# A change to a kernel

A Trainium2 kernel in raw Bass. Each change is traced through the code before it is run; then its result is given, and at the end why.

## The inputs

From the reference program:

~~~python
D_MODEL = 1024
BATCH = 1
SEQ = 1024
DEPTH = 1
DEC_BATCH = 8
DEC_SEQ = 8
PAST_LEN = 2048
PAGE_SIZE = 128
H_ATT = 8
DH_ATT = 64
H_IDX = 8
D_IDX = 64
TOPK_MAX = 256
Q_BLOCK = 128
LRU_W = 512
LRU_BLOCKS = 8
LRU_BS = LRU_W // LRU_BLOCKS
CONV_W = 4
LRU_C = 8.0
H_MEM = 4
DH_MEM = 128
N_MEM = 256
D_FF = 2816
N_BRANCH = 3
EPS = 1e-6
IN_SIZES = (H_ATT * DH_ATT, H_ATT * DH_ATT, H_ATT * DH_ATT, H_IDX * D_IDX, D_IDX, H_IDX,
            LRU_W, LRU_W, H_MEM * DH_MEM, N_BRANCH * D_MODEL)
D_IN = sum(IN_SIZES)
kernel_name = "hybrid_dsa_rglru_memxattn_macaron_step"
~~~

The reference program's inputs, by name, type and shape:

~~~text
x_prompt: float32 [1, 1024, 1024]
x_sample: float32 [8, 8, 1024]
cache_k: float32 [1, 160, 128, 8, 64]
cache_v: float32 [1, 160, 128, 8, 64]
cache_kidx: float32 [1, 160, 128, 64]
page_table: int32 [8, 16]
cache_mem_k: float32 [1, 8, 256, 4, 128]
cache_mem_v: float32 [1, 8, 256, 4, 128]
state_conv: float32 [1, 8, 3, 512]
state_h: float32 [1, 8, 512]
mem_prompt: float32 [1, 256, 1024]
norm_ffn1_g: float32 [1, 1024]
w_ffn1_in: float32 [1, 1024, 5632]
w_ffn1_out: float32 [1, 2816, 1024]
norm_mix_g: float32 [1, 1024]
w_in: float32 [1, 1024, 6728]
q_norm_g: float32 [1, 64]
k_norm_g: float32 [1, 64]
w_attn_o: float32 [1, 512, 1024]
conv_w: float32 [1, 4, 512]
conv_b: float32 [1, 512]
lru_wa: float32 [1, 8, 64, 64]
lru_ba: float32 [1, 512]
lru_wi: float32 [1, 8, 64, 64]
lru_bi: float32 [1, 512]
lru_lambda: float32 [1, 512]
w_lru_o: float32 [1, 512, 1024]
norm_mem_g: float32 [1, 1024]
w_mem_kv: float32 [1, 1024, 1024]
mem_q_norm_g: float32 [1, 128]
mem_k_norm_g: float32 [1, 128]
w_mem_o: float32 [1, 512, 1024]
w_out: float32 [1, 1024, 1024]
norm_ffn2_g: float32 [1, 1024]
w_ffn2_in: float32 [1, 1024, 5632]
w_ffn2_out: float32 [1, 2816, 1024]
~~~

## The kernel

This version passes the check below. Parts that the changes do not touch are left out, as marked.

~~~python
from contextlib import ExitStack, contextmanager
import numpy as np
import concourse.bass as bass
from concourse import mybir
F32 = mybir.dt.float32
F32R = mybir.dt.float32r
BF16 = mybir.dt.bfloat16
I32 = mybir.dt.int32
ALU = mybir.AluOpType
ACT = mybir.ActivationFunctionType
AX = mybir.AxisListType
P = 128
# ... lines 13 to 16 left out
NT = SEQ + NS
D = 1024
KT = D // P
# ... lines 20 to 29 left out
N_MEM = 256
# ... lines 31 to 36 left out
CH = [(0, 364), (364, 362), (726, 362)]
CW = 364
# ... lines 39 to 51 left out
    def at(self, name, shape, dt, offset):
        self.n += 1
        return self.nc.alloc_sbuf_tensor_at(f"{name}_{self.n}", shape, dt, offset=offset)
# ... lines 55 to 57 left out
    def sem(name):
        given.append(nc.alloc_semaphore(name=name))
        return given[-1]
# ... lines 61 to 63 left out
AT_H = 16512
AT_W = AT_H + 2 * KT * NT * 4
AT_C = AT_W + 9 * 4096
AT_X = AT_C + 4096
AT_A = AT_X + KT * NT * 4
# ... lines 69 to 72 left out
        for sem, value in job["needs"]:
# ... lines 74 to 76 left out
        at = 0
# ... lines 78 to 90 left out
        self.bank, self.x, self.chunks, self.gain, self.ones, self.hi, self.lo = bank, x, chunks, gain, ones, hi, lo
# ... lines 92 to 97 left out
        self.high, self.low, self.eps_set = sem(f"high{tag}"), sem(f"low{tag}"), sem(f"eps_set{tag}")
# ... lines 99 to 108 left out
        for c, (t0, w) in enumerate(self.chunks):
            act.activation(self.rs[:, t0:t0 + w], self.bank[c][:, 0:w], ACT.Sqrt, bias=self.eps[:, 0:1],
                           scale=1.0 / D).then_inc(self.rooted, 1)
        for n, t0, w, k in self.steps():
# ... lines 113 to 123 left out
        for n, t0, w, k in self.steps():
# ... lines 125 to 134 left out
        for n, t0, w, k in self.steps():
# ... lines 136 to 138 left out
def products(pe, out, w_hi, w_lo, a_hi, a_lo, ks, start, stop, flip=False):
    n = len(ks)
    for i, (kw, ka) in enumerate(ks):
        for j, (w, a) in enumerate(((w_hi, a_hi), (w_hi, a_lo), (w_lo, a_hi))):
            left, right = (a(ka), w(kw)) if flip else (w(kw), a(ka))
            mm = pe.matmul(out, left, right, start=(start and i == 0 and j == 0),
                           stop=(stop and i == n - 1 and j == 2))
    return mm
def ffn(nc, sem, mem, bank, norm, x, h_hi, h_lo, raw, w_hi, w_lo, w_in, w_out, tag):
# ... lines 148 to 152 left out
    loaded = [sem(f"unit_loaded{i}{tag}") for i in range(3)]
    high = sem(f"unit_high{tag}")
    low = sem(f"unit_low{tag}")
# ... lines 156 to 175 left out
    with nc.Block() as block:
        @block.sync
        def _(sp):
            with sp.Fori(0, G) as i:
                for u in range(6):
                    sp.wait_ge(low, i * 6 + u + 1)
                    dst = raw[:, u % 3, :]
                    dst = dst.rearrange("p (k n) -> p k n", k=KT) if u < 4 else \
                        dst.rearrange("p (a n) -> p a n", a=1)
                    sp.dma_start(dst, src(i, u)).then_inc(loaded[u % 3], 16)
        @block.gpsimd
        def _(pool):
            def low_part(i, u):
                pool.wait_ge(high, i * 6 + u + 1)
                pool.tensor_tensor(w_lo[:, u % 3, :], raw[:, u % 3, :], w_hi[:, u % 3, :].bitcast(F32),
                                   ALU.subtract).then_inc(low, 1)
            pool.sem_inc(low, RING)
            low_part(0, 0)
            low_part(0, 1)
            norm.on_pool(pool)
            with pool.Fori(0, G - 1) as i:
                for u in range(2, 6):
                    low_part(i, u)
                for u in range(2):
                    low_part(i + 1, u)
            for u in range(2, 6):
                low_part(G - 1, u)
# ... lines 203 to 235 left out
        def high_part(act, i, u, first=False):
            if u in (1, 2):
                act.wait_ge(out_ready, i * XC + XC)
            elif u in (3, 5):
                act.wait_ge(gate_ready, i * 6 + (3 if u == 3 else 6))
            elif u == 4:
                act.wait_ge(up_ready, i * 6 + 3)
            elif not first:
                act.wait_ge(up_ready, i * 6)
            act.wait_ge(loaded[u % 3], i * 32 + 16 * (u // 3 + 1))
            act.copy(w_hi[:, u % 3, :], raw[:, u % 3, :]).then_inc(high, 1)
# ... lines 247 to 262 left out
        def _(act):
            act.sem_inc(silu_done, RING)
            norm.squares(act)
            high_part(act, 0, 0, True)
            high_part(act, 0, 1)
            norm.roots(act)
            with act.Fori(0, G - 1) as i:
                act_round(act, i, False)
            act_round(act, G - 1, True)
# ... lines 272 to 303 left out
def decoder_step(nc, I, O):
    ctx = ExitStack()
    with ctx:
        mem = Memory(nc)
        bank_t = ctx.enter_context(nc.psum_tensor("bank", [P, 8, 512], F32))
        bank = [bank_t[:, b, :] for b in range(8)]
        h_hi = mem.at("h_hi", [P, KT, NT], F32R, AT_H)
        h_lo = mem.at("h_lo", [P, KT, NT], F32R, AT_H + KT * NT * 4)
        raw = mem.at("raw", [P, 3, 1024], F32, AT_W)
        w_hi = mem.at("w_hi", [P, 3, 1024], F32R, AT_W + 3 * 4096)
        w_lo = mem.at("w_lo", [P, 3, 1024], F32R, AT_W + 6 * 4096)
# ... lines 315 to 329 left out
        def dram(name, shape):
            return nc.dram_tensor(name, shape, F32, kind="Internal").ap()
        x_kept = dram("x_kept", (P, KT, NT))
        scratch = {name: dram(f"kept_{name}", (n, P, NT)) for name, n in
# ... lines 334 to 352 left out
        with phase(nc) as sem:
            mem_hi, mem_lo = memory_input(nc, sem, mem, bank, ident, ones, column, I)
            mk = MemoryKeys(sem, mem, bank, ident, ones, column, raw, w_hi, w_lo, mem_hi, mem_lo, mkT, mv, I, O)
            recurrence(nc, sem, mem, bank, ident, column, mk, I, O, scratch)
        with phase(nc) as sem:
            head_norms(nc, sem, mem, bank, ident, ones, ones_half, column, qT, kT, qmT, O, scratch)
        with phase(nc) as sem:
            attention(nc, sem, mem, bank, bank_t, ident, ident16, qT, kT, qmT, mkT, mv, bias, bias_s, rep, I, O)
        with phase(nc) as sem:
            merge(nc, sem, mem, bank, x, raw, w_hi, w_lo, qT, qmT, x_kept, I, scratch)
# ... lines 363 to 365 left out
def setup(nc, sem, mem, bank, x, ident, ones, ones_half, ident16, par, misc, I):
# ... lines 367 to 389 left out
    for t, (t0, w) in enumerate(TT):
        for half in range(2):
# ... lines 392 to 396 left out
    with nc.Block() as block:
        @block.sync
        def _(sp):
            for r, n, src in params:
                sp.dma_start(prow[r:r + n, :], src).then_inc(rows_loaded, 16)
            for name, key in (("gq", "q_norm_g"), ("gk", "k_norm_g")):
                for half in range(2):
                    sp.dma_start(prow[ROWS[name]:ROWS[name] + 1, half * DH:(half + 1) * DH],
                                 I[key]).then_inc(rows_loaded, 16)
        @block.gpsimd
        def _(pool):
            pool.memset(ident[:, :], 0.0).then_inc(cleared, 1)
            pool.memset(ident16[:, :], 0.0).then_inc(cleared, 1)
            pool.memset(ones[:, :], 1.0).then_inc(made, 1)
            pool.wait_ge(cleared, 2)
            for m in (ident, ident16):
                pool.affine_select(out=m[:, :], in_=m[:, :], compare_op=ALU.not_equal, fill=1.0, base=0,
                                   pattern=[[-1, P]], channel_multiplier=1).then_inc(made, 1)
            pool.memset(cb[:, :], 0.0).then_inc(cleared, 1)
            pool.memset(cb16[:, :], 0.0).then_inc(cleared, 1)
            pool.memset(b8[:, :], 1.0).then_inc(cleared, 1)
            pool.wait_ge(cleared, 5)
            for m, fill in ((cb, BARRED), (cb16, BIG)):
                pool.affine_select(out=m[:, :], in_=m[:, :], compare_op=ALU.is_ge, fill=fill, base=0,
                                   pattern=[[-1, P]], channel_multiplier=1)
            b8v = b8[:, :]
            pool.affine_select(out=b8v, in_=b8v, compare_op=ALU.is_ge, fill=0.0, base=0,
                               pattern=[[-8, DEC_B], [0, DEC_T]], channel_multiplier=1).then_inc(boxed, 1)
            pool.wait_ge(boxed, 1)
            pool.affine_select(out=b8v, in_=b8v, compare_op=ALU.is_ge, fill=0.0, base=7,
                               pattern=[[8, DEC_B], [0, DEC_T]], channel_multiplier=-1).then_inc(boxed, 1)
            pool.wait_ge(boxed, 2)
            pool.affine_select(out=u8[:, :], in_=b8v, compare_op=ALU.is_gt, fill=0.0, base=0,
                               pattern=[[1, NS]], channel_multiplier=-1).then_inc(boxed, 1)
        @block.tensor
        def _(pe):
            transposes_pe(pe, nc, jobs, ident, bank, None, evicted, turned)
        @block.scalar
        def _(act):
            for t, (t0, w) in enumerate(TT):
                act.dma_start(xin[0:w, t, :], x_rows[t] if t < 8 else s_rows).then_inc(x_loaded[t], 16)
            transposes_evict(act, act.copy, jobs, 0, bank, turned, evicted)
        @block.vector
        def _(dve):
            dve.memset(ones_half[:, :], 0.0).then_inc(zeroed, 1)
            dve.wait_ge(zeroed, 1)
            dve.memset(ones_half[0:DH, 0:DH], 1.0).then_inc(made, 1)
            dve.memset(ones_half[DH:P, DH:P], 1.0).then_inc(made, 1)
            dve.wait_ge(boxed, 3)
            dve.wait_ge(made, 5)
            dve.tensor_copy(misc["spread"][DH:DH + H, :].rearrange("p (h t) -> p h t", h=H),
                            ident[DH:DH + H, DH:DH + H].unsqueeze(2).to_broadcast([H, H, DEC_T]))
            dve.tensor_reduce(t8[:, :], ident[0:NS, 0:NS].rearrange("p (b t) -> p t b", b=DEC_B), AX.X, ALU.add)
            dve.tensor_reduce(cb8[:, :], u8[:, :].rearrange("p (b t) -> p t b", b=DEC_B), AX.X,
                              ALU.add).then_inc(zeroed, 1)
            dve.wait_ge(zeroed, 2)
            dve.tensor_scalar(cb8[:, :], cb8[:, :], BARRED, None, ALU.mult)
            transposes_evict(dve, dve.tensor_copy, jobs, 1, bank, turned, evicted)
# ... lines 455 to 466 left out
        def _(pe):
            transposes_pe(pe, nc, jobs, ident, bank, None, evicted, turned)
        @block.scalar
        def _(act):
            transposes_evict(act, act.copy, jobs, 0, bank, turned, evicted)
        @block.vector
        def _(dve):
            transposes_evict(dve, dve.tensor_copy, jobs, 1, bank, turned, evicted)
        @block.sync
        def _(sp):
            for t, (t0, w) in enumerate(TT):
                sp.wait_ge(evicted[0], t + 1)
                sp.wait_ge(evicted[1], t + 1)
                sp.dma_start(y_rows[t] if t < 8 else s_rows, rows[0:w, t, :]).then_inc(written, 16)
            sp.wait_ge(written, 16 * len(TT))
# ... lines 482 to 504 left out
def mixing_inputs(nc, sem, mem, bank, norm, x, x_kept, h_hi, h_lo, raw, w_hi, w_lo, ident, I, O, scratch, bias, bias_s, rep, misc):
# ... lines 506 to 511 left out
    N = len(units)
    first_free = [n for n, (kind, _, _) in enumerate(units) if kind not in ("kw", "qi")][0]
    staged = [n for n in range(N) if n >= first_free]
    at = AT_X
# ... lines 516 to 538 left out
    loaded = [sem(f"mix_loaded{i}") for i in range(3)]
    high, low = sem("mix_high"), sem("mix_low")
    ready = sem("mix_ready")
# ... lines 542 to 557 left out
        kind, j, _ = units[n]
# ... lines 559 to 573 left out
    with nc.Block() as block:
        @block.sync
        def _(sp):
            sp.dma_start(x_kept, x[:, :, :]).then_inc(kept, 16)
# ... lines 578 to 580 left out
            for n in range(N + 3):
                if n < N:
                    if n >= 3:
                        sp.wait_ge(low, n - 2)
                    sp.dma_start(raw[:, n % 3, :].rearrange("p (k c) -> p k c", k=KT),
                                 w_in[:, :, units[n][2]:units[n][2] + P]).then_inc(loaded[n % 3], 16)
# ... lines 587 to 611 left out
        def _(pool):
# ... lines 613 to 625 left out
            for n in range(N):
# ... lines 627 to 629 left out
                pool.wait_ge(high, n + 1)
                pool.tensor_tensor(w_lo[:, n % 3, :], raw[:, n % 3, :], w_hi[:, n % 3, :].bitcast(F32),
                                   ALU.subtract).then_inc(low, 1)
# ... lines 633 to 641 left out
        def _(pe):
# ... lines 643 to 711 left out
            for n, (kind, j, _) in enumerate(units):
                pe.wait_ge(low, n + 1)
                hi = lambda k, n=n: w_hi[:, n % 3, k * P:(k + 1) * P]
                lo = lambda k, n=n: w_lo[:, n % 3, k * P:(k + 1) * P]
                for c, (t0, w) in enumerate(CH):
                    q = 3 * n + c
                    if n == 0:
                        pe.wait_ge(norm.low, KT * (c + 1))
# ... lines 720 to 724 left out
                    mm.then_inc(ready, 1)
# ... lines 726 to 750 left out
        def _(act):
            def high_part(n):
                act.wait_ge(loaded[n % 3], 16 * (n // 3 + 1))
                if n >= 3:
                    act.wait_ge(ready, 3 * (n - 2))
                act.copy(w_hi[:, n % 3, :], raw[:, n % 3, :]).then_inc(high, 1)
# ... lines 757 to 768 left out
            act.wait_ge(norm.low, KT * len(CH))
            act.wait_ge(kept, 16)
            for n, (kind, j, _) in enumerate(units):
                if n + 2 < N:
                    high_part(n + 2)
                for c, (t0, w) in enumerate(CH):
                    q = 3 * n + c
                    act.wait_ge(ready, q + 1)
# ... lines 777 to 786 left out
                    if f == ACT.Copy:
                        act.copy(dst, src).then_inc(evicted, 1)
                    else:
                        act.activation(dst, src, f).then_inc(evicted, 1)
                    if n == 1 and c == 0:
                        for t, (a, rows) in enumerate(TT):
                            act.wait_ge(kw_turned, t + 1)
                            act.copy(kw_rows[0:rows, t, :], bank[3 + t % 4][0:rows, 0:DH + H]).then_inc(kw_copied, 1)
# ... lines 795 to 802 left out
                    if 0 <= s - 2 <= ix.sample_jobs and (s - 2) % DEC_B == DEC_B - 1 or s - 2 == ix.sample_jobs:
# ... lines 804 to 806 left out
                        act.copy(S_s[:, c4 * 512:c4 * 512 + w4], bank[5][0:NS, 0:w4]).then_inc(s_evicted, 1)
# ... lines 808 to 823 left out
        def _(dve):
# ... lines 825 to 829 left out
            dve.wait_ge(norm.low, KT * len(CH))
# ... lines 831 to 901 left out
def head_norms(nc, sem, mem, bank, ident, ones, ones_half, column, qT, kT, qmT, O, scratch):
    tiles = [("k", j) for j in range(4)] + [("q", j) for j in range(4)] + [("qm", j) for j in range(4)]
    N = len(tiles)
# ... lines 905 to 913 left out
    loaded = [sem(f"head_loaded{n}") for n in range(N)]
# ... lines 915 to 919 left out
    with nc.Block() as block:
        @block.sync
        def _(sp):
            for n, (kind, j) in enumerate(tiles):
                sp.dma_start(place[kind][:, j, :], scratch[kind][j]).then_inc(loaded[n], 16)
            kp = O["new_k_prompt"][0, 0].rearrange("(t p) h d -> p t (h d)", p=P)
            ks = O["new_k_sample"][0].rearrange("b t h d -> (b t) (h d)")
            for j in range(4):
                sp.wait_ge(evicted, 3 * (j + 1))
                sp.dma_start(kp[:, :, j * P:(j + 1) * P], rows[:, j % 2, 0:8, :]).then_inc(stored[j % 2], 16)
                sp.dma_start(ks[:, j * P:(j + 1) * P], rows[0:NS, j % 2, 8, :]).then_inc(stored[j % 2], 16)
            for s in range(2):
                sp.wait_ge(stored[s], 64)
        @block.scalar
        def _(act):
            for n, (kind, j) in enumerate(tiles):
                act.wait_ge(loaded[n], 16)
                if n >= 2:
                    act.wait_ge(summed, n - 1)
                act.activation(sq[:, n % 2, :], place[kind][:, j, :], ACT.Square).then_inc(squared, 1)
            act.wait_ge(summed, N)
            act.wait_ge(set_up, SETS)
            for c, (t0, w) in enumerate(CH):
                act.activation(rs[:, t0:t0 + w], bank[c][0:R, 0:w], ACT.Sqrt, bias=eps[:, 0:1]).then_inc(rooted, 1)
            for j in range(4):
                if j >= 2:
                    act.wait_ge(stored[j % 2], 32)
                for g, (a, b) in enumerate(V_TILES):
                    act.wait_ge(turned, 3 * j + g + 1)
                    r = P if g < 2 else NS
                    act.copy(rows[0:r, j % 2, a:b, :], bank[6 + (3 * j + g) % 2][0:r, 0:(b - a) * P].rearrange(
                        "p (t c) -> p t c", c=P)).then_inc(evicted, 1)
# ... lines 952 to 1010 left out
def recurrence(nc, sem, mem, bank, ident, column, mk, I, O, scratch):
    at = AT_A
# ... lines 1013 to 1027 left out
    at = AT_H + 8 * 4096
# ... lines 1029 to 1031 left out
    at = AT_X + 8192
# ... lines 1033 to 1038 left out
    x_in = [sem("lx_in0"), sem("lx_in1")]
# ... lines 1040 to 1045 left out
    conv_done, gates, gated, powers, rooted, y_done, y_out = (sem("conv_done"), sem("lru_gates"), sem("lru_gated"),
# ... lines 1047 to 1050 left out
    with nc.Block() as block:
        @block.sync
        def _(sp):
# ... lines 1054 to 1058 left out
            sp.dma_start(state[:, :], I["state_conv"][0].rearrange("b s c -> (b s) c")).then_inc(state_in, 16)
            for j in range(LT + 2):
                if j < LT:
                    if j >= 2:
                        sp.wait_ge(x_used, j - 1)
                    sp.dma_start(xp[:, j % 2, 3:XP], scratch["lx"][j][:, 0:SEQ]).then_inc(x_in[j % 2], 16)
                    sp.dma_start(xs[:, j % 2, :, 3:3 + DEC_T], scratch["lx"][j][:, SEQ:NT].rearrange(
                        "p (b t) -> p b t", b=DEC_B)).then_inc(x_in[j % 2], 16)
                if 1 <= j <= LT:
                    if j >= 3:
                        sp.wait_ge(y_done, j - 2)
                    sp.dma_start(gl[:, (j - 1) % 2, :], scratch["lg"][j - 1]).then_inc(gl_in[(j - 1) % 2], 16)
                if j >= 2:
                    sp.wait_ge(y_done, j - 1)
                    sp.dma_start(scratch["y"][j - 2], hh[:, :]).then_inc(y_out, 16)
# ... lines 1074 to 1082 left out
        def _(pool):
            for n in range(3):
                mk.load(pool, n)
            for n in range(mk.N):
                mk.split_low(pool, n)
                if n + 3 < mk.N:
                    mk.load(pool, n + 3)
        @block.tensor
        def _(pe):
# ... lines 1092 to 1096 left out
            for j in range(LT):
                pe.wait_ge(conv_done, j + 1)
                if j >= 1:
                    pe.wait_ge(gated, 6 * j)
                for g in range(2):
                    for c, (t0, w) in enumerate(CH):
                        pe.matmul(bank[3 * g + c][:, 0:w], wab[:, g, j, :], conv2[:, j % 2, t0:t0 + w], start=True,
                                  stop=True).then_inc(gates, 1)
# ... lines 1105 to 1110 left out
            pe.wait_ge(gated, 6 * LT)
            mk.turn(pe)
            pe.wait_ge(y_done, LT)
            pe.wait_ge(mk.copied, mk.N)
# ... lines 1115 to 1118 left out
        def _(act):
# ... lines 1120 to 1123 left out
            for j in range(LT + 1):
                if j < LT:
# ... lines 1126 to 1128 left out
                    for g, (dst, b) in enumerate(((r, "ba"), (ig, "bi"))):
                        for c, (t0, w) in enumerate(CH):
                            act.wait_ge(gates, 6 * j + 3 * g + c + 1)
                            act.activation(dst[:, t0:t0 + w], bank[3 * g + c][:, 0:w], ACT.Sigmoid,
                                           bias=column(b, j)).then_inc(gated, 1)
                    act.wait_ge(lam, 2)
                    act.wait_ge(gated, 6 * j + 6)
# ... lines 1136 to 1141 left out
                if j < LT:
                    for n in (2 * j, 2 * j + 1):
                        if n + 2 < mk.N:
                            mk.split_high(act, n + 2)
                        mk.copy(act, n)
# ... lines 1147 to 1152 left out
            act.copy(tails[:, :], bank[6][0:36, :]).then_inc(tail_copied, 1)
        @block.vector
        def _(dve):
# ... lines 1156 to 1166 left out
            def convolve(j):
# ... lines 1168 to 1170 left out
                dve.wait_ge(x_in[s], 32 * (j // 2 + 1))
# ... lines 1172 to 1190 left out
            def inputs(j):
                r, ig, a, th, conv = (t[:, j % 2, :] for t in (r2, ig2, a2, th2, conv2))
                dve.wait_ge(gated, 6 * j + 6)
# ... lines 1194 to 1248 left out
def memory_input(nc, sem, mem, bank, ident, ones, column, I):
    at = AT_H
    m_in = mem.at("m_in", [P, 2, D], F32, at)
    mT = mem.at("mT", [P, KT, N_MEM], F32, at + 8192)
    m_hi = mem.at("m_hi", [P, KT, N_MEM], F32R, at + 16384)
    m_lo = mem.at("m_lo", [P, KT, N_MEM], F32R, at + 24576)
    m_loaded, turned = sem("m_loaded"), sem("m_turned")
    evicted = [sem("m_evicted0"), sem("m_evicted1")]
    jobs = [dict(src=[m_in[:, t, (4 * half + q) * P:(4 * half + q + 1) * P] for q in range(4)],
                 dst=mT[:, 4 * half:4 * half + 4, t * P:(t + 1) * P],
                 psum=lambda b: b.rearrange("p (q n) -> p q n", q=4), needs=[(m_loaded, 16)])
            for t in range(2) for half in range(2)]
    with nc.Block() as block:
        @block.sync
        def _(sp):
            sp.dma_start(m_in[:, :, :], I["mem_prompt"][0].rearrange("(t p) d -> p t d", p=P)).then_inc(m_loaded, 16)
        @block.tensor
        def _(pe):
            transposes_pe(pe, nc, jobs, ident, bank, None, evicted, turned)
        @block.scalar
        def _(act):
            transposes_evict(act, act.copy, jobs, 0, bank, turned, evicted)
        @block.vector
        def _(dve):
            transposes_evict(dve, dve.tensor_copy, jobs, 1, bank, turned, evicted)
    norm = Norm(sem, mem, bank, mT, N_MEM, [(0, N_MEM)], column("g_mem", 0, KT), ones, m_hi, m_lo, "_mem", at + 32768)
    with nc.Block() as block:
        @block.tensor
        def _(pe):
            norm.on_pe(pe)
        @block.scalar
        def _(act):
            norm.squares(act)
            norm.roots(act)
        @block.vector
        def _(dve):
            norm.on_dve(dve)
        @block.gpsimd
        def _(pool):
            norm.on_pool(pool)
    return m_hi, m_lo
class MemoryKeys:
    def __init__(self, sem, mem, bank, ident, ones, column, raw, w_hi, w_lo, m_hi, m_lo, mkT, mv, I, O):
        self.bank, self.ident, self.ones, self.column = bank, ident, ones, column
        self.raw, self.w_hi, self.w_lo, self.m_hi, self.m_lo = raw, w_hi, w_lo, m_hi, m_lo
        self.mkT, self.mv, self.I, self.O = mkT, mv, I, O
        self.sq = mem.at("mk_sq", [P, 4, N_MEM], F32, AT_H)
        self.rs = mem.at("mk_rs", [P, 4, N_MEM], F32, AT_H + 4096)
        self.rows = mem.at("mk_rows", [P, 2, 512], F32, AT_H + 8192)
        self.eps = mem.at("mk_eps", [P, 1], F32, AT_H + 12288)
        self.loaded = [sem(f"mkv_loaded{i}") for i in range(3)]
        self.high, self.low, self.ready, self.copied = (sem("mkv_high"), sem("mkv_low"), sem("mkv_ready"),
# ... lines 1301 to 1305 left out
        self.N = 8
    def load(self, pool, n):
        w = self.I["w_mem_kv"][0].rearrange("(k p) n -> p k n", p=P)
        if n >= 3:
            pool.wait_ge(self.low, n - 2)
        pool.dma_start(self.raw[:, n % 3, :].rearrange("p (k c) -> p k c", k=KT),
                       w[:, :, n * P:(n + 1) * P]).then_inc(self.loaded[n % 3], 16)
    def split_low(self, pool, n):
        pool.wait_ge(self.high, n + 1)
        pool.tensor_tensor(self.w_lo[:, n % 3, :], self.raw[:, n % 3, :], self.w_hi[:, n % 3, :].bitcast(F32),
                           ALU.subtract).then_inc(self.low, 1)
    def split_high(self, act, n):
        act.wait_ge(self.loaded[n % 3], 16 * (n // 3 + 1))
        if n >= 3:
            act.wait_ge(self.ready, n - 2)
        act.copy(self.w_hi[:, n % 3, :], self.raw[:, n % 3, :]).then_inc(self.high, 1)
    def multiply(self, pe, n):
        pe.wait_ge(self.low, n + 1)
# ... lines 1324 to 1327 left out
        hi = lambda k: self.w_hi[:, n % 3, k * P:(k + 1) * P]
        lo = lambda k: self.w_lo[:, n % 3, k * P:(k + 1) * P]
        ks = [(k, k) for k in range(KT)]
        out = self.bank[6 + n % 2]
        if n < 4:
            mm = products(pe, out[:, 0:N_MEM], hi, lo, lambda k: self.m_hi[:, k, :], lambda k: self.m_lo[:, k, :],
                          ks, True, True)
        else:
            for t in range(2):
                mm = products(pe, out[:, t * P:(t + 1) * P], hi, lo, lambda k: self.m_hi[:, k, t * P:(t + 1) * P],
                              lambda k: self.m_lo[:, k, t * P:(t + 1) * P], ks, True, True, flip=True)
        mm.then_inc(self.ready, 1)
    def copy(self, act, n):
        act.wait_ge(self.ready, n + 1)
        if n < 4:
            act.copy(self.mkT[:, n, :], self.bank[6 + n % 2][:, 0:N_MEM]).then_inc(self.copied, 1)
        else:
            act.copy(self.mv[:, :, (n - 4) * P:(n - 3) * P],
                     self.bank[6 + n % 2][:, 0:2 * P].rearrange("p (t c) -> p t c", t=2)).then_inc(self.copied, 1)
# ... lines 1347 to 1376 left out
    def copy_rows(self, act):
        for t in range(2):
            act.wait_ge(self.k_turned, t + 1)
            act.copy(self.rows[:, t, :], self.bank[4 + t][:, :]).then_inc(self.k_copied, 1)
    def store(self, sp):
        sp.wait_ge(self.copied, self.N)
# ... lines 1383 to 1434 left out
def attention(nc, sem, mem, bank, bank_t, ident, ident16, qT, kT, qmT, mkT, mv, bias, bias_s, rep, I, O):
    jobs, plan = attention_plan()
    at = AT_X + 8192
# ... lines 1438 to 1444 left out
    kt4 = mem.at("kt4", [P, 2, 4, 512], F32, AT_H + 12 * NT * 4)
# ... lines 1446 to 1482 left out
    for entry, _ in plan:
# ... lines 1484 to 1494 left out
    def evict(eng, copy, me, entry, turn):
# ... lines 1496 to 1500 left out
        if kind == "turn":
# ... lines 1502 to 1504 left out
            copy(pt[:, g:g + w, :], b[:, 0:w * P].rearrange("p (g n) -> p g n", n=P)).then_inc(evicted[me], 1)
        elif kind == "oturn":
# ... lines 1507 to 1509 left out
            copy(dst[:, :, i * P:(i + 1) * P], b.rearrange("p (g n) -> p g n", g=4)).then_inc(evicted[me], 1)
        elif kind == "kt":
# ... lines 1512 to 1522 left out
            copy(dst, b.rearrange("p (g n) -> p g n", g=4)).then_inc(evicted[me], 1)
        elif kind == "pt":
# ... lines 1525 to 1527 left out
            if g < 2:
                copy(pts[:, 8 * g:8 * g + 8, :], b.rearrange("p (g n) -> p g n", n=NS)).then_inc(evicted[me], 1)
            else:
                copy(pts[0:DEC_T, PAGES, :], b[0:DEC_T, 0:NS]).then_inc(evicted[me], 1)
        elif kind == "mpt":
            if entry[1] >= 1:
                eng.wait_ge(used5, use_of[("mpv", entry[1] - 1)] + 1)
            copy(ptm[:, :, :], b[:, 0:64].rearrange("p (g n) -> p g n", g=2)).then_inc(evicted[me], 1)
        elif kind == "ot":
            b_ = entry[1]
            for e in range(2):
                r, at = slice(e * DH, (e + 1) * DH), SEQ + 8 * b_
                src = b[r, 0:96].rearrange("p (j c) -> p j c", c=32)[:, :, 8 * e:8 * e + DEC_T]
                copy(qT[r, 0:3, at:at + 8], src)
                ins = copy(qT[r, 3, at:at + 8], b[r, 112 + 8 * e:120 + 8 * e])
            ins.then_inc(evicted[me], 1)
        elif kind == "mot":
            b_ = entry[1]
            src = b[:, 0:160].rearrange("p (j c) -> p j c", c=40)[:, :, 0:DEC_T]
            copy(qmT[:, :, SEQ + 8 * b_:SEQ + 8 * b_ + 8], src).then_inc(evicted[me], 1)
    with nc.Block() as block:
        @block.sync
        def _(sp):
            sp.dma_start(table[:, :], I["page_table"].rearrange("b g -> (b g)").rearrange(
# ... lines 1552 to 1555 left out
            for b in range(DEC_B):
                pages = {}
                def page(u):
                    if u not in pages:
                        at = b * PAGES + u
                        pages[u] = sp.value_load(table[0:1, at:at + 1], min_val=0, max_val=I["cache_k"].shape[1] - 1)
                    return pages[u]
                def source(name, mem_name, u):
                    if u < PAGES:
                        return I[name][0][bass.ds(page(u), 1)].rearrange("a p h d -> p (a h d)")
                    return I[mem_name][0][b].rearrange("(t p) h d -> t p (h d)", p=P)[u - PAGES]
                for u in range(UP):
                    n = b * UP + u
                    if n >= KR:
                        before = divmod(n - KR, UP)
# ... lines 1571 to 1580 left out
        def _(pool):
            pool.memset(qbd[:, :, :, :], 0.0).then_inc(built0, 1)
            pool.memset(qmbd[:, :, :, :], 0.0).then_inc(built0, 1)
            pool.wait_ge(built0, 2)
            for j in range(4):
                for e in range(2):
                    h = 2 * j + e
                    r = slice(e * DH, (e + 1) * DH)
                    if h:
                        pool.wait_ge(built, h)
                    pool.tensor_copy(qbd[r, :, j, h * 8:h * 8 + 8],
                                     qT[r, j, SEQ:NT].rearrange("p (b t) -> p b t", b=DEC_B)).then_inc(built, 1)
            pool.wait_ge(built, H)
            for h in range(H_MEM):
                pool.tensor_copy(qmbd[:, :, h, h * 8:h * 8 + 8],
                                 qmT[:, h, SEQ:NT].rearrange("p (b t) -> p b t", b=DEC_B)).then_inc(built, 1)
# ... lines 1597 to 1734 left out
        def _(act):
            for entry, turn in plan:
                kind, s = entry[0], entry[1]
                evict(act, act.copy, 0, entry, turn)
# ... lines 1739 to 1750 left out
                elif kind == "sc":
# ... lines 1752 to 1756 left out
                    act.copy(ps[:, g * 512:g * 512 + w], bank[5][:, 0:w]).then_inc(freed5, 1)
# ... lines 1758 to 1769 left out
        def _(dve):
# ... lines 1771 to 1773 left out
            for entry, turn in plan:
# ... lines 1775 to 1810 left out
                elif kind == "pv":
                    dve.wait_ge(used5, use_of[entry] + 1)
                    if s >= 1:
                        dve.wait_ge(turned, turn_of[("ot", s - 1)] + 1)
                    dve.tensor_copy(os_[:, :], bank[5][:, 0:P]).then_inc(s_norm, 1)
                    dve.wait_ge(s_norm, s + 1)
                    dve.sem_inc(freed5, 1)
                elif kind == "mpv":
                    dve.wait_ge(m_exp, s + 1)
                    dve.reciprocal(st[0:32, 5:6], st[0:32, 4:5]).then_inc(m_inv, 1)
                    dve.wait_ge(m_inv, s + 1)
                    dve.wait_ge(used5, use_of[entry] + 1)
                    if s >= 1:
                        dve.wait_ge(turned, turn_of[("mot", s - 1)] + 1)
                    dve.tensor_scalar(om_[:, :], bank[5][0:32, :], st[0:32, 5:6], None, ALU.mult).then_inc(m_norm, 1)
                    dve.wait_ge(m_norm, s + 1)
# ... lines 1827 to 1841 stand in the diff
    high, low, ready = sem("mg_high"), sem("mg_low"), sem("mg_ready")
# ... lines 1843 to 1867 stand in the diff
                pool.wait_ge(high, n + 1)
                pool.tensor_tensor(w_lo[:, n % 3, :], raw[:, n % 3, :], w_hi[:, n % 3, :].bitcast(F32),
# ... lines 1870 to 1906 stand in the diff
                if u == 1 and br < 2:
# ... lines 1908 to 1924 stand in the diff
                for half in range(2):
                    g = 2 * n + half
                    dve.wait_ge(gate_in[g % 2], 16 * (g // 2 + 1))
                    for c, (t0, w) in enumerate(CH):
                        q = 3 * g + c
                        dve.wait_ge(ready, q + 1)
                        dst = m[:, 2 * u + half, t0:t0 + w]
                        out = dst if br == 0 else gated[:, q % 2, 0:w]
                        dve.tensor_tensor(out, bank[q % 6][:, 0:w], gate[:, g % 2, t0:t0 + w],
                                          ALU.mult).then_inc(taken, 1)
# ... lines 1935 to 2002 stand in the diff
        ("new_mem_k_prompt", (1, 1, N_MEM, H_MEM, P)), ("new_mem_v_prompt", (1, 1, N_MEM, H_MEM, P)),
        ("new_conv_prompt", (1, 1, 3, LRU_W)), ("new_h_prompt", (1, 1, LRU_W)),
        ("new_k_sample", (1, DEC_B, DEC_T, H, DH)), ("new_v_sample", (1, DEC_B, DEC_T, H, DH)),
        ("new_kidx_sample", (1, DEC_B, DEC_T, DH)), ("new_conv_sample", (1, DEC_B, 3, LRU_W)),
        ("new_h_sample", (1, DEC_B, LRU_W))]
def kernel(**inputs):
    import concourse.bacc as bacc
    from concourse.bass_utils import run_bass_kernel_spmd
    nc = bacc.Bacc("TRN2", target_bir_lowering=False, num_devices=1)
    arrays = {name: np.ascontiguousarray(a) for name, a in inputs.items()}
    I = {name: nc.dram_tensor(f"in_{name}", a.shape, mybir.dt.from_np(a.dtype), kind="ExternalInput").ap()
         for name, a in arrays.items()}
    O = {name: nc.dram_tensor(f"out_{name}", shape, F32, kind="ExternalOutput").ap() for name, shape in OUTS}
    decoder_step(nc, I, O)
    r = run_bass_kernel_spmd(nc, [{f"in_{name}": a for name, a in arrays.items()}], core_ids=[0])
    return tuple(r.results[0][f"out_{name}"] for name, _ in OUTS)
~~~

## The check

Each version is built for the chip and then run in the instruction-level simulator with its race detector on. The run must end, and the outputs must be finite and agree with the reference within bounds. A version can fail by a data race, a semaphore race, a deadlock, NaN or inf, wrong values, a read of memory that it has not written, or a refusal by the build. The simulator fills memory that was never written with NaN and refuses most reads of bytes that still belong to an earlier tile.

## Change 1, to the kernel above

~~~diff
--- before.py
+++ after.py
@@ -1827,15 +1827,15 @@
                     dve.sem_inc(freed5, 1)
 def merge(nc, sem, mem, bank, x, raw, w_hi, w_lo, qT, qmT, x_kept, I, scratch):
     T4 = 4 * NT * 4
-    o_hi = [mem.at(f"mo_hi{br}", [P, 4, NT], F32R, at) for br, at in enumerate((AT_A, AT_H + 3 * T4, AT_H + 2 * T4))]
-    o_lo = [mem.at(f"mo_lo{br}", [P, 4, NT], F32R, at) for br, at in enumerate((AT_A + T4, AT_H, AT_A + T4))]
-    oy = mem.at("oy", [P, 4, NT], F32, AT_H + 4 * NT * 4)
-    gate = mem.at("gate", [P, 2, NT], F32, AT_A + 8 * NT * 4)
-    gated = mem.at("gated", [P, 2, CW], F32, AT_A + 10 * NT * 4)
+    o_hi = [mem.at(f"mo_hi{br}", [P, 4, NT], F32R, at) for br, at in enumerate((AT_A, AT_H + 3 * T4, AT_H))]
+    o_lo = [mem.at(f"mo_lo{br}", [P, 4, NT], F32R, at) for br, at in enumerate((AT_A + T4, AT_A + 2 * T4, AT_H + T4))]
+    oy = mem.at("oy", [P, 4, NT], F32, AT_H + 2 * T4)
+    gate = mem.at("gate", [P, 2, NT], F32, AT_A + 3 * T4)
+    gated = mem.at("gated", [P, 2, CW], F32, AT_A + 3 * T4 + 2 * NT * 4)
     m = mem.at("m", [P, KT, NT], F32, AT_X)
-    m_hi = mem.at("m_hi2", [P, KT, NT], F32R, AT_H)
-    m_lo = mem.at("m_lo2", [P, KT, NT], F32R, AT_H + KT * NT * 4)
-    x2 = mem.at("x2", [P, KT, NT], F32, AT_A)
+    m_hi = mem.at("m_hi2", [P, KT, NT], F32R, AT_A)
+    m_lo = mem.at("m_lo2", [P, KT, NT], F32R, AT_H + 2 * T4)
+    x2 = mem.at("x2", [P, 4, NT], F32, AT_A + 2 * T4)
     branches = [("w_attn_o", qT), ("w_mem_o", qmT), ("w_lru_o", oy)]
     gate_of = [0, 2, 1]
     loaded = [sem(f"mg_loaded{i}") for i in range(3)]
@@ -1843,25 +1843,49 @@
     y_in, gate_in = sem("y_in"), [sem("gate_in0"), sem("gate_in1")]
     o_high, o_low = sem("o_high"), sem("o_low")
     taken, added = sem("mg_taken"), sem("mg_added")
-    N = 12
+    m_high, m_low, done = sem("m_high"), sem("m_low"), sem("wo_done")
+    x_in = [sem(f"x_in{i}") for i in range(4)]
+    w_out = I["w_out"][0].rearrange("(k p) n -> p k n", p=P)
+    N1, N2 = 12, KT
+    N = N1 + N2
+    ITEMS = 6 * N1
+    def ready_after(n):
+        return 6 * (n + 1) if n < N1 else ITEMS + 3 * (n + 1 - N1)
     with nc.Block() as block:
         @block.sync
         def _(sp):
-            for n in range(N):
+            def gates(n):
                 br, u = divmod(n, 4)
-                if n == 3:
-                    sp.dma_start(oy[:, :, :], scratch["y"].rearrange("j p n -> p j n")).then_inc(y_in, 16)
-                if n >= 3:
-                    sp.wait_ge(low, n - 2)
-                w = I[branches[br][0]][0].rearrange("(k p) n -> p k n", p=P)
-                sp.dma_start(raw[:, n % 3, :].rearrange("p (k c) -> p k c", k=4),
-                             w[:, :, u * 256:(u + 1) * 256]).then_inc(loaded[n % 3], 16)
                 for half in range(2):
                     g = 2 * n + half
                     if g >= 2:
                         sp.wait_ge(taken, 3 * (g - 1))
                     sp.dma_start(gate[:, g % 2, :], scratch["g"][gate_of[br] * KT + 2 * u + half]
                                  ).then_inc(gate_in[g % 2], 16)
+            for n in range(N):
+                if n >= 3:
+                    sp.wait_ge(low, n - 2)
+                if n == N1:
+                    gates(n - 1)
+                if n >= N1:
+                    j = n - N1
+                    sp.dma_start(raw[:, n % 3, :].rearrange("p (k c) -> p k c", k=KT),
+                                 w_out[:, :, j * P:(j + 1) * P]).then_inc(loaded[n % 3], 16)
+                    if j == 0:
+                        sp.wait_ge(ready, ready_after(7))
+                    if j >= 4:
+                        sp.wait_ge(done, 3 * (j - 3))
+                    sp.dma_start(x2[:, j % 4, :], x_kept[:, j, :]).then_inc(x_in[j % 4], 16)
+                    continue
+                br, u = divmod(n, 4)
+                w = I[branches[br][0]][0].rearrange("(k p) n -> p k n", p=P)
+                sp.dma_start(raw[:, n % 3, :].rearrange("p (k c) -> p k c", k=4),
+                             w[:, :, u * 256:(u + 1) * 256]).then_inc(loaded[n % 3], 16)
+                if n >= 1:
+                    gates(n - 1)
+                if n == 3:
+                    sp.wait_ge(o_low, 8)
+                    sp.dma_start(oy[:, :, :], scratch["y"].rearrange("j p n -> p j n")).then_inc(y_in, 16)
         @block.gpsimd
         def _(pool):
             for n in range(N):
@@ -1870,37 +1894,61 @@
                                    ALU.subtract).then_inc(low, 1)
         @block.tensor
         def _(pe):
-            for n in range(N):
+            for n in range(N1):
                 br, u = divmod(n, 4)
                 pe.wait_ge(low, n + 1)
-                pe.wait_ge(o_low, 4 * (br + 1))
                 for half in range(2):
                     for c, (t0, w) in enumerate(CH):
                         q = 3 * (2 * n + half) + c
                         if q >= 6:
                             pe.wait_ge(taken, q - 5)
-                        mm = products(pe, bank[q % 6][:, 0:w],
-                                      lambda k: w_hi[:, n % 3, k * 256 + half * P:k * 256 + half * P + P],
-                                      lambda k: w_lo[:, n % 3, k * 256 + half * P:k * 256 + half * P + P],
-                                      lambda k: o_hi[br][:, k, t0:t0 + w], lambda k: o_lo[br][:, k, t0:t0 + w],
-                                      [(k, k) for k in range(4)], True, True)
+                        for k in range(4):
+                            if u == 0 and half == 0 and c == 0:
+                                pe.wait_ge(o_low, 4 * br + k + 1)
+                            mm = products(pe, bank[q % 6][:, 0:w],
+                                          lambda k: w_hi[:, n % 3, k * 256 + half * P:k * 256 + half * P + P],
+                                          lambda k: w_lo[:, n % 3, k * 256 + half * P:k * 256 + half * P + P],
+                                          lambda k: o_hi[br][:, k, t0:t0 + w], lambda k: o_lo[br][:, k, t0:t0 + w],
+                                          [(k, k)], k == 0, k == 3)
                         mm.then_inc(ready, 1)
+            for j in range(N2):
+                n = N1 + j
+                pe.wait_ge(low, n + 1)
+                for c, (t0, w) in enumerate(CH):
+                    q = ITEMS + 3 * j + c
+                    if q - 6 < ITEMS:
+                        pe.wait_ge(taken, q - 5)
+                    else:
+                        pe.wait_ge(done, q - 5 - ITEMS)
+                    for k in range(KT):
+                        if j == 0:
+                            pe.wait_ge(m_low, 3 * k + c + 1)
+                        mm = products(pe, bank[q % 6][:, 0:w], lambda k: w_hi[:, n % 3, k * P:(k + 1) * P],
+                                      lambda k: w_lo[:, n % 3, k * P:(k + 1) * P], lambda k: m_hi[:, k, t0:t0 + w],
+                                      lambda k: m_lo[:, k, t0:t0 + w], [(k, k)], k == 0, k == KT - 1)
+                    mm.then_inc(ready, 1)
         @block.scalar
         def _(act):
             def high_part(n):
                 act.wait_ge(loaded[n % 3], 16 * (n // 3 + 1))
                 if n >= 3:
-                    act.wait_ge(ready, 6 * (n - 2))
+                    act.wait_ge(ready, ready_after(n - 3))
                 act.copy(w_hi[:, n % 3, :], raw[:, n % 3, :]).then_inc(high, 1)
             def split(br):
                 if br == 2:
                     act.wait_ge(y_in, 16)
-                if br:
-                    act.wait_ge(o_low, 4 * br)
                 for k in range(4):
                     act.copy(o_hi[br][:, k, :], branches[br][1][:, k, :]).then_inc(o_high, 1)
+            def merged_high(n):
+                for half in range(2):
+                    for c, (t0, w) in enumerate(CH):
+                        k = 2 * (n - 8) + half
+                        act.wait_ge(added, 24 + 3 * k + c + 1)
+                        if n == 8 and half == 0 and c == 0:
+                            act.wait_ge(ready, ready_after(7))
+                        act.copy(m_hi[:, k, t0:t0 + w], m[:, k, t0:t0 + w]).then_inc(m_high, 1)
+            high_part(0)
             split(0)
-            high_part(0)
             high_part(1)
             for n in range(N):
                 br, u = divmod(n, 4)
@@ -1908,17 +1956,29 @@
                     split(br + 1)
                 if n + 2 < N:
                     high_part(n + 2)
+                if 8 <= n < N1:
+                    merged_high(n)
         @block.vector
         def _(dve):
             def split(br):
+                if br == 1:
+                    dve.wait_ge(o_low, 4)
                 if br == 2:
-                    dve.wait_ge(ready, 24)
+                    dve.wait_ge(o_low, 8)
                 for k in range(4):
                     dve.wait_ge(o_high, 4 * br + k + 1)
                     dve.tensor_tensor(o_lo[br][:, k, :], branches[br][1][:, k, :], o_hi[br][:, k, :].bitcast(F32),
                                       ALU.subtract).then_inc(o_low, 1)
+            def merged_low(i):
+                k, c = divmod(i, 3)
+                t0, w = CH[c]
+                if i == 0:
+                    dve.wait_ge(ready, ready_after(7))
+                dve.wait_ge(m_high, i + 1)
+                dve.tensor_tensor(m_lo[:, k, t0:t0 + w], m[:, k, t0:t0 + w], m_hi[:, k, t0:t0 + w].bitcast(F32),
+                                  ALU.subtract).then_inc(m_low, 1)
             split(0)
-            for n in range(N):
+            for n in range(N1):
                 br, u = divmod(n, 4)
                 if u == 1 and br < 2:
                     split(br + 1)
@@ -1935,68 +1995,15 @@
                         if br:
                             dve.wait_ge(taken, q + 1)
                             dve.tensor_tensor(dst, dst, gated[:, q % 2, 0:w], ALU.add).then_inc(added, 1)
-    loaded = [sem(f"wo_loaded{i}") for i in range(3)]
-    high, low, ready, done = sem("wo_high"), sem("wo_low"), sem("wo_ready"), sem("wo_done")
-    m_high, m_low, x_in = sem("m_high"), sem("m_low"), sem("x_in")
-    w_out = I["w_out"][0].rearrange("(k p) n -> p k n", p=P)
-    N2 = KT
-    with nc.Block() as block:
-        @block.sync
-        def _(sp):
-            for n in range(N2):
-                if n == 3:
-                    sp.dma_start(x2[:, :, :], x_kept).then_inc(x_in, 16)
-                if n >= 3:
-                    sp.wait_ge(low, n - 2)
-                sp.dma_start(raw[:, n % 3, :].rearrange("p (k c) -> p k c", k=KT),
-                             w_out[:, :, n * P:(n + 1) * P]).then_inc(loaded[n % 3], 16)
-        @block.gpsimd
-        def _(pool):
-            for n in range(N2):
-                pool.wait_ge(high, n + 1)
-                pool.tensor_tensor(w_lo[:, n % 3, :], raw[:, n % 3, :], w_hi[:, n % 3, :].bitcast(F32),
-                                   ALU.subtract).then_inc(low, 1)
-        @block.tensor
-        def _(pe):
-            for n in range(N2):
-                pe.wait_ge(low, n + 1)
+                        if q >= 50:
+                            merged_low(q - 50)
+            merged_low(22)
+            merged_low(23)
+            for j in range(N2):
+                dve.wait_ge(x_in[j % 4], 16 * (j // 4 + 1))
                 for c, (t0, w) in enumerate(CH):
-                    q = 3 * n + c
-                    if q >= 6:
-                        pe.wait_ge(done, q - 5)
-                    for k in range(KT):
-                        if n == 0 and c == 0:
-                            pe.wait_ge(m_low, k + 1)
-                        mm = products(pe, bank[q % 6][:, 0:w], lambda k: w_hi[:, n % 3, k * P:(k + 1) * P],
-                                      lambda k: w_lo[:, n % 3, k * P:(k + 1) * P], lambda k: m_hi[:, k, t0:t0 + w],
-                                      lambda k: m_lo[:, k, t0:t0 + w], [(k, k)], k == 0, k == KT - 1)
-                    mm.then_inc(ready, 1)
-        @block.scalar
-        def _(act):
-            def high_part(n):
-                act.wait_ge(loaded[n % 3], 16 * (n // 3 + 1))
-                if n >= 3:
-                    act.wait_ge(ready, 3 * (n - 2))
-                act.copy(w_hi[:, n % 3, :], raw[:, n % 3, :]).then_inc(high, 1)
-            for k in range(KT):
-                act.copy(m_hi[:, k, :], m[:, k, :]).then_inc(m_high, 1)
-                if k < 2:
-                    high_part(k)
-            for n in range(2, N2):
-                high_part(n)
-        @block.vector
-        def _(dve):
-            for k in range(KT):
-                dve.wait_ge(m_high, k + 1)
-                dve.tensor_tensor(m_lo[:, k, :], m[:, k, :], m_hi[:, k, :].bitcast(F32),
-                                  ALU.subtract).then_inc(m_low, 1)
-            dve.wait_ge(m_low, KT)
-            dve.wait_ge(x_in, 16)
-            for n in range(N2):
-                for c, (t0, w) in enumerate(CH):
-                    q = 3 * n + c
-                    dve.wait_ge(ready, q + 1)
-                    dve.tensor_tensor(x[:, n, t0:t0 + w], bank[q % 6][:, 0:w], x2[:, n, t0:t0 + w],
+                    dve.wait_ge(ready, ITEMS + 3 * j + c + 1)
+                    dve.tensor_tensor(x[:, j, t0:t0 + w], bank[(ITEMS + 3 * j + c) % 6][:, 0:w], x2[:, j % 4, t0:t0 + w],
                                       ALU.add).then_inc(done, 1)
 OUTS = [("y_prompt", (1, SEQ, D)), ("y_sample", (DEC_B, DEC_T, D)), ("new_k_prompt", (1, 1, SEQ, H, DH)),
         ("new_v_prompt", (1, 1, SEQ, H, DH)), ("new_kidx_prompt", (1, 1, SEQ, DH)),
~~~

### Trace

1. The diff hunk by hunk.
   - Hunk 1: `o_hi`, `o_lo`, `oy`, `gate`, `gated`, `m_hi` are re-placed. `x2` shrinks to four slots.
   - Hunk 2: two blocks become one with N1=12, N2=8, N=20, ITEMS=72. There are four `x_in` semaphores, and SP issues gate loads one unit late through `gates(n - 1)`.
   - Hunk 3: PE waits for `o_low` per k and gains the w_out loop on the same six banks. ACT loses its `o_low` wait and gains `merged_high`.
   - Hunk 4: DVE gains `merged_low(q - 50)` inside the item loop. `split` gets new waits.
   - Hunk 5: the second block goes, and with it its waits on `m_low`, `x_in`, `done` and the block boundary. Two trailing `merged_low` calls and the x2 add replace it.

2. Space. NT=1088, so T4=17408 bytes. AT_W=86144, AT_C=123008, AT_X=127104, AT_A=161920. `gate` starts at 161920+52224=214144 and takes 8704, to 222848. `gated` takes 2912, to 225760. The Trainium skill gives 229376 active bytes per partition, with 16 KiB reserved for descriptors. AT_H=16512 lies just above 16384, which fits a reserve at the bottom. That leaves 3616 bytes above `gated`, if nothing else sits there. Lines 315 to 329 and 334 to 352, which place `x`, `qT`, `qmT`, are left out.

3. Overlays of the first part. `oy` moves to AT_H+2*T4. Can its load overwrite a source still being split? SP does `sp.wait_ge(o_low, 8)` first. The eighth `o_low` means both the qT and the qmT splits have been read by DVE, and DVE waited on `o_high` for ACT's reads. `o_hi[2]` at AT_H and `o_lo[2]` at AT_H+T4 come after `act.wait_ge(y_in, 16)`, hence after the same event. The removed `act.wait_ge(o_low, 4 * br)` is covered for br=2. For br=1, `o_hi1` keeps its old address. Closed as far as the printed lines go.

4. Overlays of the second part. `m_hi` at AT_A covers `o_hi[0]` and `o_lo[0]`; `m_lo` covers `oy` and `o_hi[1]`; `x2` covers `o_lo[1]`. Writers of all three wait `ready_after(7)` = 48, meaning PE has completed branches 0 and 1. DVE's read of `oy` is finished before `merged_low(0)`: item 50 waits ready 51, and PE's item 48 waited `o_low` 12. Closed.

5. x2 slots. j=4 waits `done` 3, which is slot 0's three adds; j=7 waits 12, slot 3's. DVE waits `x_in[j % 4]` at 16*(j//4+1), one load in flight per semaphore because reuse waits for consumption. Closed by `sp.wait_ge(done, 3 * (j - 3))`.

6. PSUM. Item q uses bank q % 6. For q=72, `q - 6 < ITEMS` gives taken 67, i.e. item 66 was read. For q=77, taken 72. For q=78, `done` 1. Each reuse waits for its bank's reader, and start/stop are k == 0 and k at the end within one bank. Closed.

7. SP order, first and middle trips. n=1 loads weights 1, then `gates(0)` for g=0,1 with no wait. n=2 loads weights 2, then g=2 waits taken 3 and g=3 waits taken 6. n=3 waits low 1, then g=4 and g=5 wait taken 9 and 12, then `o_low` 8. DVE reaches `split(1)` at its n=1, after only six items, and ACT's `split(1)` stands at n=1 before `high_part(3)`. No cycle. ACT's `split(2)` at n=5 waits y_in, issued in SP's n=3. Also clear.

8. Does DVE's new wait inside the item loop ever starve something that ACT needs? Start with the first trip. DVE at q=50 does `merged_low(0)` and waits `m_high` 1. ACT at n=8 first runs `high_part(10)`: loaded[1] at 64 and ready 48. SP issues weights 10 after `gates(8)` of trip 9, whose larger wait is taken 48. That is available, so ACT goes on to `merged_high(8)`; `added` 25 came from item 48. Passes.

9. Middle trip: q=56 does `merged_low(6)` and waits `m_high` 7. The count after `merged_high(8)` is 6, so ACT must get into n=9. There `high_part(11)` needs loaded[2] at 64 and ready 54. Weights 11 are issued in SP's n=11, after `gates(9)` of n=10, whose waits are taken 51 and 54. DVE has taken 57 items at q=56. Passes, and `merged_high(9)` brings `m_high` to 12 when units 8 and 9 are added.

10. Next trip: q=62 (unit 10, half 0, c=2). DVE increments `taken` to 63, adds, then calls `merged_low(12)`, which does `dve.wait_ge(m_high, i + 1)` with 13. The first twelve increments come from n=8 and n=9; the thirteenth belongs to `merged_high(10)`, in ACT's n=10.

11. ACT's n=10 runs `if n + 2 < N: high_part(n + 2)` before `merged_high(n)`. `high_part(12)` waits `loaded[0]` at 16*(12//3+1)=80. Units 0, 3, 6, 9 give 64; the last 16 come only from unit 12, the first w_out tile.

12. SP's n=12 is the one trip where the order flips: `if n == N1: gates(n - 1)` stands above the `sp.dma_start(raw[...], w_out[...])`. `gates(11)` covers g=22 and g=23. g=22 waits taken 3*21=63, which item 62 supplies. g=23 waits taken 3*22=66, which needs items 63, 64 and 65.

13. Can items 63 to 65 be taken? They are DVE instructions behind the blocked `merged_low(12)` in the same stream, and the item loop cannot pass its wait. No other engine increments `taken`. So DVE waits for ACT's `m_high` 13, ACT for the DMA's `loaded[0]` 80, SP for `taken` 66, and `taken` for DVE. All three counts are fixed by the code, so no timing gets round the cycle.

14. Is an extra increment hidden anywhere? `m_high` is incremented only in `merged_high`, and `loaded[0]` only in the two SP weight loads. The DVE call is at the level of `if br:`, inside the c loop, since q=62 is the second item after the lag of two. The one gap before it, unit 10's gate tiles g=20 and g=21, were issued in SP's n=11 with waits 57 and 60, so DVE does reach q=62. The cycle stands.

15. Remaining places. The final x writes cover `m` if x shares AT_X. ready 73 requires `m_low` 22, and `merged_low(22)` and `(23)` precede the x writes on DVE and touch row 7 only. x row 7 is written much later. No earlier fault appears there.

16. Weighing. The overlays and PSUM reuse are ordered by printed waits, and the space total fits on the stated assumption. The circular wait among DVE, ACT and SP at item 62 is met on every schedule, before the w_out stage starts. The forecast is a hang.

Verdict before the run: it deadlocks (chance of passing: 3 in 100).

### Result

The version deadlocked.

~~~text
DeadlockException: Deadlock detected!
simulate(): machine quiescent with 49 timeline(s) still parked — deadlock:
  core 0 I-21047: parked on SemWait { wait: SyncWait { sync_type: semaphore, id: 111, ant_name: Some("mg_taken"), wait_mode: sem_ge_imm, wait_value: Some(66), wait_reg: None }, receive_overhead_ns: 0 }
  core 0 I-21103: parked on SemWait { wait: SyncWait { sync_type: semaphore, id: 103, ant_name: Some("mg_high"), wait_mode: sem_ge_imm, wait_value: Some(13), wait_reg: None }, receive_overhead_ns: 35 }
  core 0 I-22036: parked on SemWait { wait: SyncWait { sync_type: semaphore, id: 111, ant_name: Some("mg_taken"), wait_mode: sem_ge_imm, wait_value: Some(64), wait_reg: None }, receive_overhead_ns: 29 }
[cut]
~~~

## Trying a fix

Steps 10 to 13 found this. The parked `mg_taken` 66 is SP's wait for g=23; `mg_high` 13 is Pool's for unit 12, and `mg_taken` 64 is PE's for item 69. The message is cut before DVE and ACT. Weights 12 must be issued before `gates(11)`.

~~~diff
--- before.py
+++ after.py
@@ -1866,6 +1866,4 @@
                 if n >= 3:
                     sp.wait_ge(low, n - 2)
-                if n == N1:
-                    gates(n - 1)
                 if n >= N1:
                     j = n - N1
@@ -1873,4 +1871,5 @@
                                  w_out[:, :, j * P:(j + 1) * P]).then_inc(loaded[n % 3], 16)
                     if j == 0:
+                        gates(n - 1)
                         sp.wait_ge(ready, ready_after(7))
                     if j >= 4:
~~~

Weights 12 then need only `low` 10, so ACT's `high_part(12)` and `merged_high(10)` run and DVE passes item 62. Weights 13 follow `taken` 66, which DVE reaches before item 68 asks for `m_high` 19. Slot 0 of `raw` stays guarded by `low` 10. No count or address changes. The remaining risk is a fault in the w_out stage, which has never run, or a tensor in the left-out lines under `gate`, whose region now reaches 225760. Chance of passing: 88 in 100.

The patched version passed the check.

The run confirms that the cycle is gone and that the w_out stage finishes; the patched version was not run on a chip. The patch cures the fault and gives up nothing of the change. "Weights 12 must be issued before `gates(11)`" is too strong: ahead of g=23's wait is enough, and `merged_high(10)` before `high_part(12)` would also break the cycle. The forecast's 225760 is the end of `gated`; `gate` ends at 222848.

## Why change 1 failed

The rule comes from the code: a wait ends only when its count has been reached, and each engine runs its waits in program order. Before the change, each trip issued its weights ahead of its own gate tiles, and the w_out loads and the split of `m` stood in a later block, so no `taken` wait depended on them. The counts are fixed by the code, so a chip would hang as well (not run).

The trace in hindsight. The forecast of a hang was right, and by the real cause. Steps 10 to 13 decided it, and they hold.

Step 14 is false in "q=62 is the second item after the lag of two": the calls start at q=50 with i=0, so q=62 gives i=12, the thirteenth call. Its conclusion does not depend on this. Step 1 also places the call `merged_low(q - 50)` in hunk 4; that hunk only defines `merged_low`, and the call stands in hunk 5. Nothing rests on it.

Steps 2, 3 and 15 rested on left-out placements, of `x`, `qT` and `qmT`. The patched version, whose patch moves no buffer, passed, which settles the space and overlay doubts for the simulator. The trace named no second fault, and the run showed none.

To carry over. When two pipelined stages are merged into one block, walk the trip at the seam on every engine: check that a load the next stage needs is not issued behind a wait whose increments come from an engine that is itself waiting, directly or through other engines, for that load.
